# A change to a kernel

A Trainium2 kernel in Tile. Each change is traced through the code before it is run; then its result is given, and at the end why.

## The inputs

From the reference program:

~~~python
D_MODEL = 1024
BATCH = 1
SEQ = 512
DEPTH = 2
N_A_LAYERS = DEPTH // 2
N_B_LAYERS = DEPTH - N_A_LAYERS
D_SSM = D_MODEL
SSM_GROUP = 16
N_GROUPS = D_SSM // SSM_GROUP
STATE = 64
N_HEADS = 16
HEAD_DIM = 64
D_ATT = N_HEADS * HEAD_DIM
D_FF = 2816
CONV_W = 3
Q_BLOCK = 128
EPS = 1e-6
DT_MIN = 1e-3
DT_MAX = 1e-1
kernel_name = "yoco_s5_stickbreaking_convffn"
_drawn_inputs = setup_inputs
def setup_inputs(seed: int = 0) -> dict:
    key = jax.random.key(seed)
    ks = jax.random.split(key, 24)
    f32 = jnp.float32
    nrm = lambda k, shape, s: jax.random.normal(k, shape, f32) * s
    n_idx = jnp.arange(STATE, dtype=f32)
    return {
        "x": jax.random.normal(ks[0], (BATCH, SEQ, D_MODEL), f32),
        "norm_mix": 1.0 + nrm(ks[1], (DEPTH, D_MODEL), 0.02),
        "norm_ffn": 1.0 + nrm(ks[2], (DEPTH, D_MODEL), 0.02),
        "norm_kv": 1.0 + nrm(ks[3], (D_MODEL,), 0.02),
        "norm_final": 1.0 + nrm(ks[4], (D_MODEL,), 0.02),
        "ssm_w_in": nrm(ks[5], (N_A_LAYERS, D_MODEL, D_SSM), D_MODEL ** -0.5),
        "ssm_a_re": -0.5 * jnp.exp(nrm(ks[6], (N_A_LAYERS, N_GROUPS, STATE), 0.05)),
        "ssm_a_im": math.pi * n_idx + nrm(ks[7], (N_A_LAYERS, N_GROUPS, STATE), 0.01),
        "ssm_log_dt": jax.random.uniform(ks[8], (N_A_LAYERS, N_GROUPS), f32,
                                         minval=math.log(DT_MIN), maxval=math.log(DT_MAX)),
        "ssm_b_re": nrm(ks[9], (N_A_LAYERS, N_GROUPS, STATE, SSM_GROUP), (2 * SSM_GROUP) ** -0.5),
        "ssm_b_im": nrm(ks[10], (N_A_LAYERS, N_GROUPS, STATE, SSM_GROUP), (2 * SSM_GROUP) ** -0.5),
        "ssm_c_re": nrm(ks[11], (N_A_LAYERS, N_GROUPS, SSM_GROUP, STATE), (2 * STATE) ** -0.5),
        "ssm_c_im": nrm(ks[12], (N_A_LAYERS, N_GROUPS, SSM_GROUP, STATE), (2 * STATE) ** -0.5),
        "ssm_d": nrm(ks[13], (N_A_LAYERS, N_GROUPS, SSM_GROUP), 1.0),
        "ssm_w_glu": nrm(ks[14], (N_A_LAYERS, D_SSM, 2 * D_MODEL), D_SSM ** -0.5),
        "kv_w": nrm(ks[15], (D_MODEL, 2 * D_ATT), D_MODEL ** -0.5),
        "attn_w_q": nrm(ks[16], (N_B_LAYERS, D_MODEL, D_ATT), D_MODEL ** -0.5),
        "attn_w_o": nrm(ks[17], (N_B_LAYERS, D_ATT, D_MODEL), D_ATT ** -0.5),
        "ffn_w_up": nrm(ks[18], (DEPTH, D_MODEL, 2 * D_FF), D_MODEL ** -0.5),
        "ffn_conv_w": nrm(ks[19], (DEPTH, CONV_W, 1, D_FF), CONV_W ** -0.5),
        "ffn_conv_b": nrm(ks[20], (DEPTH, D_FF), 0.01),
        "ffn_w_down": nrm(ks[21], (DEPTH, D_FF, D_MODEL), D_FF ** -0.5),
    }
def setup_inputs(seed=0):
    import zlib
    import numpy as np
    out = dict(_drawn_inputs(seed))
    spreads = {}
    factors = {'norm_mix': 5.397,
     'norm_ffn': 2.792,
     'norm_kv': 5.365,
     'norm_final': 2.871,
     'ssm_a_re': 8.0,
     'ssm_b_re': 3.203,
     'ssm_b_im': 3.168,
     'ssm_c_re': 3.215,
     'ssm_c_im': 3.161,
     'ffn_conv_b': 8.0}
    for name, (base, spread) in spreads.items():
        noise = np.random.default_rng([zlib.crc32(name.encode()), seed]).standard_normal(out[name].shape)
        drawn = base * np.exp(spread * noise) if base else spread * noise
        out[name] = __import__('jax').numpy.asarray(drawn.astype(out[name].dtype))
    for name, factor in factors.items():
        out[name] = (out[name] * factor).astype(out[name].dtype)
    return out
~~~

## The kernel

This version passes the check below. Parts that the changes do not touch are left out, as marked.

~~~python
from contextlib import ExitStack
import concourse.bass as bass
import concourse.tile as tile
from concourse import mybir
from concourse._compat import with_exitstack
F32 = mybir.dt.float32
F32R = mybir.dt.float32r
I32 = mybir.dt.int32
AF = mybir.ActivationFunctionType
ALU = mybir.AluOpType
MUL, ADD, SUB, MAX, MIN = ALU.mult, ALU.add, ALU.subtract, ALU.max, ALU.min
PSUM = bass.MemoryType.PSUM
DRAM = bass.MemoryType.DRAM
P = 128
S = 512
KT = 8
NH = 16
FT = 22
FF_CHUNKS = ((0, 8), (8, 15), (15, 22))
EPS = 1e-6
AW = 22
MAGIC = 12582912.0
NMIX0, NFFN0, NKV, NMIX1, NFFN1, NFIN = range(6)
def bc(ap, axis, shape):
    return ap.unsqueeze(axis).to_broadcast(shape)
@with_exitstack
def trunk(ctx: ExitStack, tc: tile.TileContext, A, out):
    nc = tc.nc
    V, SC, PE, GP = nc.vector, nc.scalar, nc.tensor, nc.gpsimd
    const = ctx.enter_context(tc.tile_pool(name="const", bufs=1))
    wp = ctx.enter_context(tc.tile_pool(name="wp", bufs=3))
    tp = ctx.enter_context(tc.tile_pool(name="tp", bufs=42))
    sm = ctx.enter_context(tc.tile_pool(name="sm", bufs=2))
    ps = ctx.enter_context(tc.tile_pool(name="ps", bufs=8, space=PSUM))
    dr = ctx.enter_context(tc.tile_pool(name="dr", bufs=3, space=DRAM))
    def T(name, dt=F32):
        return tp.tile([P, S], dt, tag="t", name=name)
    def B(name):
        return ps.tile([P, S], F32, tag="b", name=name)
    def mm(o, lhsT, rhs, start, stop):
        PE.matmul(o, lhsT=lhsT, rhs=rhs, start=start, stop=stop, skip_group_check=True)
    def stt(o, a, s, b, op0, op1, eng=None):
        (eng or V).scalar_tensor_tensor(out=o, in0=a, scalar=s, in1=b, op0=op0, op1=op1)
    def tt(o, a, b, op, eng=None):
        (eng or V).tensor_tensor(out=o, in0=a, in1=b, op=op)
    def ts(o, a, s1, s2=None, op0=MUL, op1=None):
        if s2 is None:
            V.tensor_scalar(out=o, in0=a, scalar1=s1, scalar2=None, op0=op0)
        else:
            V.tensor_scalar(out=o, in0=a, scalar1=s1, scalar2=s2, op0=op0, op1=op1)
    x = const.tile([P, KT, S], F32, name="x")
    for k in range(KT):
        nc.sync.dma_start(out=x[:, k], in_=A["xT"][:, k])
    cst = const.tile([P, 6, KT], F32, name="gn")
    nc.scalar.dma_start(out=cst, in_=A["gn"])
    ident = const.tile([P, P], F32, name="ident")
    nc.scalar.dma_start(out=ident, in_=A["ident"])
    ones = const.tile([P, P], F32, name="ones")
    GP.memset(ones, 1.0)
    def gcol(i, k):
        return cst[:, i, k:k + 1]
    def load_split(src, cols, gain=None, name="w"):
        raw = wp.tile([P, 8 * P], F32, tag="raw", name=name + "r", bufs=4)[:, :cols * P]
        nc.sync.dma_start(out=raw, in_=src)
        if gain is not None:
            r3 = raw.rearrange("p (k n) -> p k n", n=P)
            tt(r3, r3, bc(cst[:, gain, :], 2, [P, KT, P]), MUL)
        hi = wp.tile([P, 8 * P], F32R, tag="hi", name=name + "h")[:, :cols * P]
        lo = wp.tile([P, 8 * P], F32R, tag="lo", name=name + "l")[:, :cols * P]
        SC.copy(out=hi, in_=raw)
        tt(lo, raw, hi, SUB)
        return hi, lo
    def gemm(bank, w, xs, first=True, last=True):
        hi, lo = w
        n = len(xs)
        for k, (xh, xl) in enumerate(xs):
            c = slice(k * P, (k + 1) * P)
            mm(bank, hi[:, c], xh, first and k == 0, False)
            mm(bank, hi[:, c], xl, False, False)
            mm(bank, lo[:, c], xh, False, last and k == n - 1)
    def split_x(k, gain, perm=False):
        xk = x[:, k]
        h, l = T("xh", F32R), T("xl", F32R)
        ho, lo_ = h, l
        if perm:
            xk = xk.rearrange("p (c j) -> p j c", j=8)
            ho = h.rearrange("p (j c) -> p j c", j=8)
            lo_ = l.rearrange("p (j c) -> p j c", j=8)
        if gain is None:
            SC.copy(out=ho, in_=xk)
            tt(lo_, xk, ho, SUB)
        else:
            SC.activation(out=ho, in_=xk, func=AF.Copy, scale=gcol(gain, k))
            stt(lo_, xk, gcol(gain, k), ho, MUL, SUB)
        return h, l
    class Stat:
        def __init__(self):
            self.acc = None
        def add(self, k):
            sq = T("sq")
            SC.activation(out=sq, in_=x[:, k], func=AF.Square)
            if self.acc is None:
                self.acc = sq
            else:
                tt(self.acc, self.acc, sq, ADD)
        def finish(self):
            b = B("stat")
            for i in range(4):
                mm(b[:, i:i + 1], self.acc[:, i * P:(i + 1) * P], ones[:, 0:1], True, True)
            v = sm.tile([P, 4], F32, name="sv")
            ts(v, b[:, 0:4], 1.0 / 1024.0, EPS, MUL, ADD)
            it = sm.tile([P, 4], I32, name="si")
            ts(it, v.bitcast(I32), 1, op0=ALU.logical_shift_right)
            f = sm.tile([P, 4], F32, name="sf")
            V.tensor_copy(out=f, in_=it)
            yi = sm.tile([P, 4], I32, name="sy")
            ts(yi, f, -1.0, 1597463007.0, MUL, ADD)
            r = sm.tile([P, 4], F32, name="sr0")
            V.tensor_copy(out=r, in_=yi.bitcast(F32))
            for n in range(3):
                q = sm.tile([P, 4], F32, name="sq2")
                tt(q, r, r, MUL)
                stt(q, q, -0.5, v, MUL, MUL)
                r2 = sm.tile([P, 4], F32, name=f"sr{n + 1}")
# ... lines 125 to 127 left out
            dg3 = dg.rearrange("p (a c) -> p a c", c=P)
            tt(dg3, bc(ident, 1, [P, 4, P]), bc(r, 2, [P, 4, P]), MUL)
            b2 = B("rbp")
            mm(b2, ones, dg, True, True)
            rb = T("rb")
            SC.copy(out=rb, in_=b2)
            return rb, r
    def s5(xs, rb, st_next):
        with tc.tile_pool(name="s5", bufs=1) as sp, ExitStack() as wctx:
            def L(name, shape, bufs=None, dt=F32):
                return sp.tile([P] + shape, dt, name=name, **({"bufs": bufs} if bufs else {}))
# ... lines 139 to 143 left out
            def T16(name):
                return T(name).rearrange("p (a h) -> p a h", h=16)
            br, bi, ci = T16("br"), T16("bi"), T16("ci")
            cr = L("cr", [32, 16])
# ... lines 148 to 151 left out
            pp = pctx.enter_context(tc.tile_pool(name="s5p", bufs=1))
            def s32(dt=F32):
                cnt[0] += 1
                return pp.tile([P, 32], dt, name=f"q{cnt[0]}")
            def op2(a, b, op):
                o = s32()
                tt(o, a, b, op)
                return o
            def exp_acc(z):
                zc, k, r, p = s32(), s32(), s32(), s32()
# ... lines 162 to 173 left out
                stt(o, p, 1.0, e.bitcast(F32), ADD, MUL)
                return o
            dt = exp_acc(ldt)
            mag = exp_acc(op2(are, dt, MUL))
# ... lines 178 to 220 left out
            def cmul(xr, xi, yr, yi, o_r, o_i, tmp):
                ta, tb = tmp
                tt(ta, xr, yr, MUL)
                tt(tb, xi, yi, MUL)
                tt(o_r, ta, tb, SUB)
                tt(ta, xr, yi, MUL)
                tt(tb, xi, yr, MUL)
                tt(o_i, ta, tb, ADD)
# ... lines 229 to 276 left out
            for half in range(2):
                hp = slice(16 * half, 16 * half + 16)
                tbh = tb[:, :, hp]
                for lv in range(6):
                    n = 1 << lv
                    sh = [P, 2, 16, n]
                    q1, q2 = (wp.tile([P, 8 * P], F32, tag="raw", name="tq", bufs=4)
# ... lines 284 to 290 left out
            sp2 = wctx.enter_context(tc.tile_pool(name="s5w", bufs=2))
            def v4(t, a=4):
                return t.rearrange("p (a b) -> p a b", a=a)
            sh8 = [P, 4, 8, 16]
            def v5(t):
                return t.rearrange("p (a e h) -> p a e h", a=4, e=8)
            ys = []
            for n in range(KT):
# ... lines 299 to 305 left out
                us = dr.tile([8, 16, 8, 64], F32, tag="us", name="us")
# ... lines 307 to 324 left out
                kx = sp2.tile([P, 240], F32, name="kx")
# ... lines 326 to 328 left out
                ksc = dr.tile([8, 16, 240], F32, tag="ks", name="ks")
                nc.sync.dma_start(out=ksc.rearrange("g h k -> (g h) k"), in_=kx)
                mt8 = sp2.tile([P, 8, 128], F32, name="m8")
# ... lines 332 to 343 left out
                for b_ in (bnr, bni):
# ... lines 345 to 347 left out
                    bt = T("bts")
                    SC.copy(out=bt, in_=pb)
                    bts.append(bt)
                vb = B("v")
                vb4 = vb.rearrange("p (r q c) -> p r q c", r=2, q=4)
                for ri in range(2):
                    for q in range(4):
                        for g2 in range(2):
                            mm(vb4[64 * g2:64 * g2 + 64, ri, q],
                               v4(bts[ri])[:, q, 64 * g2:64 * g2 + 64], u83[:, g2 * 4 + q], True, True)
                tc_, ts_ = tb[:, 0, pr].rearrange("p q c -> p (q c)"), tb[:, 1, pr].rearrange("p q c -> p (q c)")
                sh2 = [P, 2, 256]
                p1, p2 = T("p1"), T("p2")
                a1, a2 = v4(p1, 2), v4(p2, 2)
                tt(a1, v4(vb, 2), bc(tc_, 1, sh2), MUL)
                tt(a2, v4(vb, 2), bc(ts_, 1, sh2), MUL)
                wv = T("wv")
                tt(wv[:, 0:256], a1[:, 0], a2[:, 1], ADD)
                tt(wv[:, 256:512], a1[:, 1], a2[:, 0], SUB)
                rv = T("rv")
                m_ = sp2.tile([P, 256], F32, name="mt")
                m4 = v4(m_)
                GP.tensor_copy(out=m4, in_=bc(mg8[:, pr], 2, [P, 4, 64]))
                GP.memset(m4[:, :, 0:1].rearrange("p q o -> p (q o)"), 0.0)
                for ri in range(2):
                    c = slice(256 * ri, 256 * ri + 256)
                    V.tensor_tensor_scan(out=rv[:, c], data0=m_, data1=wv[:, c], initial=0.0, op0=MUL, op1=ADD)
                p1, p2 = T("p1"), T("p2")
                a1, a2 = v4(p1, 2), v4(p2, 2)
                tt(a1, v4(rv, 2), bc(tc_, 1, sh2), MUL)
                tt(a2, v4(rv, 2), bc(ts_, 1, sh2), MUL)
                xv = T("xv")
                xv4 = xv.rearrange("p (r q c) -> p r q c", r=2, q=4)
                GP.memset(xv4[:, :, :, 0:1].rearrange("p r q o -> p (r q) o"), 0.0)
                r1 = p1.rearrange("p (r q c) -> p r q c", r=2, q=4)
                r2_ = p2.rearrange("p (r q c) -> p r q c", r=2, q=4)
                tt(xv4[:, 0, :, 1:64], r1[:, 0, :, 0:63], r2_[:, 1, :, 0:63], SUB)
                tt(xv4[:, 1, :, 1:64], r1[:, 1, :, 0:63], r2_[:, 0, :, 0:63], ADD)
                yb = B("y")
                yb3 = v4(yb)
                for q in range(4):
                    for g2 in range(2):
                        mm(yb3[64 * g2:64 * g2 + 64, q], u83[:, g2 * 4 + q], mt8[:, 2 * q + g2], q == 0, False)
                for q in range(4):
                    for ri, cm in ((0, cmr), (1, cmn)):
                        for g2 in range(2):
                            rows = slice(64 * g2, 64 * g2 + 64)
                            mm(yb3[rows, q], xv4[rows, ri, q], v4(cm)[rows, q], False, ri == 1)
                y8 = T("y8")
                SC.activation(out=y8.rearrange("p (j q h) -> p q j h", q=4, j=8),
                              in_=yb.rearrange("p (q j h) -> p q j h", q=4, j=8), func=AF.Gelu_apprx_tanh)
                yt = B("yt")
                yt3 = v4(yt, 8)
                for j in range(8):
                    for g2 in range(2):
                        rows = slice(64 * g2, 64 * g2 + 64)
                        mm(yt3[rows, j], y8[rows, 64 * j:64 * j + 64], ident[rows, rows], True, True)
                yh, yl = T("yh", F32R), T("yl", F32R)
                SC.copy(out=yh, in_=yt)
                tt(yl, yt, yh, SUB)
                ys.append((yh, yl))
        for n in range(KT):
            wv_ = load_split(A["w_glu"][n, 0], 8, name="wv")
            bv = B("glv")
            gemm(bv, wv_, ys)
            wg_ = load_split(A["w_glu"][n, 1], 8, name="wg")
            bg = B("glg")
            gemm(bg, wg_, ys)
            sg = T("sg")
            SC.activation(out=sg, in_=bg, func=AF.Sigmoid)
            tt(sg, bv, sg, MUL)
            xn = x[:, n].rearrange("p (c j) -> p j c", j=8)
            tt(xn, xn, sg.rearrange("p (j c) -> p j c", j=8), ADD)
            st_next(n)
    def ffn(layer, xs, rb, st_next):
        cw = const.tile([P, FT, 4], F32, name=f"cw{layer}")
        nc.scalar.dma_start(out=cw, in_=A["conv"][layer])
        for ci, (f0, f1) in enumerate(FF_CHUNKS):
            acts = []
            for f in range(f0, f1):
                wg = load_split(A["w_up"][layer, f, 0], 8, name="wg")
                bg = B("fg")
                gemm(bg, wg, xs)
                wu = load_split(A["w_up"][layer, f, 1], 8, name="wu")
                bu = B("fu")
                gemm(bu, wu, xs)
                g = T("g")
                tt(g, bg, rb, MUL)
                acc = T("acc")
                SC.activation(out=acc, in_=g, func=AF.Identity, scale=cw[:, f, 2:3], bias=cw[:, f, 3:4])
                stt(acc[:, 1:], g[:, :S - 1], cw[:, f, 1:2], acc[:, 1:], MUL, ADD)
                stt(acc[:, 2:], g[:, :S - 2], cw[:, f, 0:1], acc[:, 2:], MUL, ADD)
                s = T("s")
                SC.activation(out=s, in_=acc, func=AF.Silu)
                u = T("u")
                tt(u, bu, rb, MUL)
                tt(u, u, s, MUL)
                ah, al = T("ah", F32R), T("al", F32R)
                SC.copy(out=ah, in_=u)
                tt(al, u, ah, SUB)
                acts.append((ah, al))
            for n in range(KT):
                w = load_split(A["w_dn"][layer, n][:, f0 * P:f1 * P], f1 - f0, name="wd")
                bd = B("fd")
                gemm(bd, w, acts)
                tt(x[:, n], x[:, n], bd, ADD)
                if ci == len(FF_CHUNKS) - 1:
                    st_next(n)
    def attention(xs, rb, rtok, st_next):
        with tc.tile_pool(name="at", bufs=1) as ap:
            tri = ap.tile([P, P], F32R, name="tri")
            onr = ap.tile([P, P], F32R, name="onr")
            idr = ap.tile([P, P], F32R, name="idr")
            mkr = ap.tile([P, P], F32R, name="mkr")
            for t, n in ((tri, "ntri"), (onr, "nones"), (idr, "ident"), (mkr, "mask")):
                raw = T("cr")
                nc.scalar.dma_start(out=raw[:, 0:P], in_=A[n])
                V.tensor_copy(out=t, in_=raw[:, 0:P])
            lnexp = tc.keep_in_program_order(SC.preload_act_table_set("natural_log_exp_and_others"))
            def W2(name, dt=F32):
                return ap.tile([P, S], dt, tag="aw", name=name, bufs=AW)
            def proj_kq(pair):
                res = []
                for nm, gain, sc in (("w_k", NKV, 1.0), ("w_q", NMIX1, 0.125)):
                    w = load_split(A[nm][pair], 8, gain=gain, name=nm)
                    b = B(nm)
                    gemm(b, w, xs)
                    t = T("kq")
                    stt(t, b, sc, rb, MUL, MUL)
                    h, l = T("kqh", F32R), T("kql", F32R)
                    SC.copy(out=h, in_=t)
                    tt(l, t, h, SUB)
                    res.append((h, l))
                    yield res
            def proj_v(pair):
                w = load_split(A["w_v"][pair], 8, gain=NKV, name="w_v")
                b = B("v")
                vv = ap.tile([P, 4, 2, P], F32R, tag="vv", name="vv", bufs=2)
                for half in range(2):
                    for i in (2 * half, 2 * half + 1):
                        c = slice(i * P, i * P + P)
                        for k, (xh, xl) in enumerate(xs):
                            kc = slice(k * P, k * P + P)
                            mm(b[:, c], xh[:, c], w[0][:, kc], i == 0 and k == 0, False)
                            mm(b[:, c], xh[:, c], w[1][:, kc], False, False)
                            mm(b[:, c], xl[:, c], w[0][:, kc], False, k == KT - 1)
                    if half == 1:
                        t = T("vt")
                        t3 = t.rearrange("p (i n) -> p i n", n=P)
                        tt(t3, b.rearrange("p (i n) -> p i n", n=P), bc(rtok, 2, [P, 4, P]), MUL)
                        for e in range(2):
                            hp = slice(64 * e, 64 * e + 64)
                            lp = slice(64 - 64 * e, 128 - 64 * e)
                            src = t3[:, :, 64 * e:64 * e + 64]
                            SC.copy(out=vv[:, :, e, hp], in_=src)
                            tt(vv[:, :, e, lp], src, vv[:, :, e, hp], SUB)
                    yield vv
            width = {0: 512, 1: 384, 2: 256, 3: 128}
            place = {0: (2, 0), 1: (0, 0), 3: (0, 384), 2: (1, 0)}
            banks = ((512, (1, 3)), (256, (2,)), (512, (0,)))
            class Head:
                def __init__(self, e, res, ot):
                    self.e, self.res, self.ot = e, res, ot
                    self.rows = slice(64 * e, 64 * e + 64)
                def at(self, kb, skip=0):
                    i, c0 = place[kb]
                    return self.z[i][:, c0 + skip * P:c0 + width[kb]]
                def scores(self):
                    (kh, kl), (qh, ql) = self.res["kq"]
                    rows = self.rows
                    self.z = [B(f"z{i}") for i in range(3)]
                    for kb in (1, 3, 2, 0):
                        o = self.at(kb)
                        kc = slice(kb * P, kb * P + P)
                        q = slice(kb * P, S)
                        mm(o, kh[rows, kc], qh[rows, q], kb != 3, False)
                        mm(o, kh[rows, kc], ql[rows, q], False, False)
                        mm(o, kl[rows, kc], qh[rows, q], False, False)
                        mm(o[:, 0:P], idr, mkr, False, False)
                def softplus(self):
                    ts_ = [W2("t")[:, :wd] for wd, _ in banks]
                    zs = [z[:, :wd] for z, (wd, _) in zip(self.z, banks)]
                    with tc.issue_after(lnexp.ins):
                        for t, z in zip(ts_, zs):
                            SC.activation(out=t, in_=z, func=AF.Abs)
                        for t in ts_:
                            SC.activation(out=t, in_=t, func=AF.Exp, scale=-1.0)
                        for t in ts_:
                            SC.activation(out=t, in_=t, func=AF.Ln, bias=1.0)
                    self.L = []
                    for t, z, (wd, _) in zip(ts_, zs, banks):
                        stt(t, z, 0.0, t, MAX, ADD)
                        lh, ll = W2("lh", F32R), W2("ll", F32R)
                        V.tensor_copy(out=lh[:, :wd], in_=t)
                        tt(ll[:, :wd], t, lh[:, :wd], SUB)
                        self.L.append((lh, ll))
                def cumulate(self):
                    for i, (wd, kbs) in enumerate(banks):
                        for kb in kbs:
                            c0 = place[kb][1]
                            for l in self.L[i]:
                                src = l[:, c0:c0 + width[kb]]
                                mm(self.at(kb), tri, src, False, False)
                                for k0 in range(kb):
                                    mm(self.at(k0, kb - k0), onr, src, False, False)
                def weights(self):
                    self.w = []
                    for z, (wd, _) in zip(self.z, banks):
                        w, wh, wl = W2("w"), W2("wh", F32R), W2("wl", F32R)
                        with tc.issue_after(lnexp.ins):
                            SC.activation(out=wh[:, :wd], in_=z[:, :wd], func=AF.Exp)
                            SC.activation(out=w[:, :wd], in_=z[:, :wd], func=AF.Exp)
                        tt(wl[:, :wd], w[:, :wd], wh[:, :wd], SUB)
                        self.w.append((wh, wl))
                def values(self):
                    ob = B("ob")
                    first = True
                    for i, (wd, kbs) in enumerate(banks):
                        for kb in kbs:
                            c0 = place[kb][1]
                            for wx in self.w[i]:
                                mm(ob[:, kb * P:S], self.res["v"][:, kb, self.e], wx[:, c0:c0 + width[kb]],
                                   first, kb == 0)
                                first = False
                    e, rows = self.e, self.rows
                    tl = W2("ol")
                    lrows = slice(64 - 64 * e, 128 - 64 * e)
                    SC.copy(out=tl[rows], in_=ob[lrows])
                    tt(self.ot[rows], ob[rows], tl[rows], ADD)
            def dense(pair):
                res = {}
                if pair >= 8:
                    for _ in range(4):
                        yield res
                    return
                kq, v = proj_kq(pair), proj_v(pair)
                for g, nm in ((kq, "kq"), (kq, "kq"), (v, "v"), (v, "v")):
                    res[nm] = next(g)
                    yield res
            for res in dense(0):
                pass
            os_ = []
            def new_heads(res):
                ot = T("o")
                os_.append(ot)
                return [Head(e, res, ot) for e in range(2)]
            heads = new_heads(res)
            heads[0].scores()
            heads[0].softplus()
            for pair in range(8):
                filler = dense(pair + 1)
                for e in range(2):
                    cur = heads[e]
                    if e == 0:
                        nxt = heads[1]
                        nxt.scores()
                    elif pair < 7:
                        nheads = new_heads(res)
                        nxt = nheads[0]
                        nxt.scores()
                    else:
                        nxt = None
                    cur.cumulate()
                    cur.weights()
                    if nxt is not None:
                        nxt.softplus()
                    res = next(filler)
                    cur.values()
                    res = next(filler)
                if pair < 7:
                    heads = nheads
            osp = []
            for ot in os_:
                oh, ol = T("oh", F32R), T("ol", F32R)
                SC.copy(out=oh, in_=ot)
                tt(ol, ot, oh, SUB)
                osp.append((oh, ol))
        for n in range(KT):
            w = load_split(A["w_o"][n], 8, name="wo")
            b = B("wo")
            gemm(b, w, osp)
            tt(x[:, n], x[:, n], b, ADD)
            st_next(n)
    class Next:
        def __init__(self, gain, split=True):
            self.st, self.gain, self.xs, self.split = Stat(), gain, [], split
        def __call__(self, n):
            self.st.add(n)
            if self.split:
                self.xs.append(split_x(n, self.gain))
    n0 = Next(NMIX0, split=False)
    xs = []
    for k in range(KT):
        n0(k)
        xs.append(split_x(k, NMIX0, perm=True))
    rb, _ = n0.st.finish()
    stages = A.get("stages", 4)
    nx = Next(NFFN0)
    s5(xs, rb, nx)
    if stages > 1:
        rb, _ = nx.st.finish()
        n2 = Next(None)
        ffn(0, nx.xs, rb, n2)
        if stages > 2:
            rb, rtok = n2.st.finish()
            n3 = Next(NFFN1)
            attention(n2.xs, rb, rtok, n3)
            if stages > 3:
                rb, _ = n3.st.finish()
                n4 = Next(None, split=False)
                ffn(1, n3.xs, rb, n4)
                rb, _ = n4.st.finish()
                for k in range(KT):
                    y = T("yo")
                    stt(y, x[:, k], gcol(NFIN, k), rb, MUL, MUL)
                    nc.sync.dma_start(out=out[:, k], in_=y)
                return
    for k in range(KT):
        nc.sync.dma_start(out=out[:, k], in_=x[:, k])
def _arrays(i):
    import numpy as np
    def units(w):
        k, n = w.shape
        return w.reshape(k // P, P, n // P, P).transpose(2, 1, 0, 3).reshape(n // P, P, k)
    def perm(n):
        return np.arange(n).reshape(8, 4, 2, 16).transpose(0, 2, 1, 3).reshape(-1)
    def states(a):
        return a.reshape(32, 2, 64, -1).transpose(1, 2, 0, 3).reshape(P, 32, -1)
    g = np.stack([i["norm_mix"][0], i["norm_ffn"][0], i["norm_kv"], i["norm_mix"][1], i["norm_ffn"][1], i["norm_final"]])
    pm = perm(1024)
    a = {}
    a["xT"] = i["x"][0].T.reshape(KT, P, S).transpose(1, 0, 2)
    a["gn"] = g.reshape(6, KT, P).transpose(2, 0, 1)
    a["w_in"] = units(i["ssm_w_in"][0][:, pm])
    wg = i["ssm_w_glu"][0][pm]
    a["w_glu"] = np.stack([units(wg[:, :1024]), units(wg[:, 1024:])], 1)
    a["a_re"] = states(i["ssm_a_re"][0])[:, :, 0]
    a["a_im"] = states(i["ssm_a_im"][0])[:, :, 0]
    a["ldt"] = states(np.broadcast_to(i["ssm_log_dt"][0][:, None], (64, 64)))[:, :, 0]
    a["b_re"] = states(i["ssm_b_re"][0])
    a["b_im"] = states(i["ssm_b_im"][0])
    a["c_re"] = states(i["ssm_c_re"][0].transpose(0, 2, 1))
    a["c_im"] = states(i["ssm_c_im"][0].transpose(0, 2, 1))
    a["sd"] = i["ssm_d"][0].reshape(8, P).T
    a["eye16"] = np.tile(np.eye(16, dtype=np.float32), (8, 1))
    a["ident"] = np.eye(P, dtype=np.float32)
    a["ntri"] = -np.tril(np.ones((P, P), np.float32))
    a["nones"] = -np.ones((P, P), np.float32)
    a["mask"] = np.tril(np.ones((P, P), np.float32)) * np.float32(-1e30)
    a["w_k"] = units(i["kv_w"][:, :1024])
    a["w_v"] = units(i["kv_w"][:, 1024:])
    a["w_q"] = units(i["attn_w_q"][0])
    a["w_o"] = units(i["attn_w_o"][0])
    up = i["ffn_w_up"]
    a["w_up"] = np.stack([np.stack([units(up[l][:, :2816]), units(up[l][:, 2816:])], 1) for l in range(2)])
    a["w_dn"] = np.stack([units(i["ffn_w_down"][l]) for l in range(2)])
    cv = np.concatenate([i["ffn_conv_w"][:, :, 0, :], i["ffn_conv_b"][:, None, :]], 1)
    a["conv"] = cv.reshape(2, 4, FT, P).transpose(0, 3, 2, 1)
    return {k: np.ascontiguousarray(v) for k, v in a.items()}
def kernel(**inputs):
    import numpy as _np
    import concourse.bacc as _bacc
    from concourse.bass_utils import run_bass_kernel_spmd as _run
    nc = _bacc.Bacc("TRN2", target_bir_lowering=False, num_devices=1)
    arrays, aps = {}, {}
    for name, a in _arrays({k: _np.asarray(v) for k, v in inputs.items()}).items():
        arrays[f"in_{name}"] = a
        aps[name] = nc.dram_tensor(f"in_{name}", a.shape, mybir.dt.from_np(a.dtype), kind="ExternalInput").ap()
    out = nc.dram_tensor("out_y", (P, KT, S), F32, kind="ExternalOutput").ap()
# ... lines 717 to 719 left out
    y = r.results[0]["out_y"]
    return _np.ascontiguousarray(y.transpose(1, 0, 2).reshape(1024, S).T)[None]
~~~

## The check

Each version is built for the chip and then run in the instruction-level simulator with its race detector on. The run must end, and the outputs must be finite and agree with the reference within bounds. A version can fail by a data race, a semaphore race, a deadlock, NaN or inf, wrong values, a read of memory that it has not written, or a refusal by the build. The simulator fills memory that was never written with NaN and refuses most reads of bytes that still belong to an earlier tile. Tile gives a tile its slot at its first write; tiles of one tag take their slots in the order in which the code first writes them, while other ready work may be reordered; a deadlock over slots is found when the kernel is built. The race detector takes semaphore waits and drains, with what follows from them, as order. Queue order serves between TensorE's matmuls and transposes, except in the row-tile case below; on another engine it does not order a compute instruction's write after an earlier compute instruction's read, whatever the distance. It also counts as data races, when nothing orders them, two engines on one PSUM bank and 32-partition quadrant, reads included; two matmuls from different row tiles of one tiling mode into one bank and quadrant; and two Pool instructions in which different Q7 cores both read or both write the same 16 partitions, the cores being counted from each operand's start partition. A wait on an engine's compute instruction covers its earlier compute instructions. Most reads of SBUF or PSUM bytes last written under another tensor's name are refused, padding included.

## Change 1, to the kernel above

~~~diff
--- before.py
+++ after.py
@@ -63,21 +63,24 @@
         raw = wp.tile([P, 8 * P], F32, tag="raw", name=name + "r", bufs=4)[:, :cols * P]
         nc.sync.dma_start(out=raw, in_=src)
         if gain is not None:
-            r3 = raw.rearrange("p (k n) -> p k n", n=P)
-            tt(r3, r3, bc(cst[:, gain, :], 2, [P, KT, P]), MUL)
+            i, ks = gain if isinstance(gain, tuple) else (gain, slice(0, KT))
+            g = cst[:, i, ks]
+            n = ks.stop - ks.start
+            r3 = raw.rearrange("p (k n) -> p k n", k=n)
+            tt(r3, r3, bc(g, 2, [P, n, 8 * P // n]), MUL)
         hi = wp.tile([P, 8 * P], F32R, tag="hi", name=name + "h")[:, :cols * P]
         lo = wp.tile([P, 8 * P], F32R, tag="lo", name=name + "l")[:, :cols * P]
         SC.copy(out=hi, in_=raw)
         tt(lo, raw, hi, SUB)
         return hi, lo
-    def gemm(bank, w, xs, first=True, last=True):
+    def gemm(bank, w, xs, k0=0, k1=KT):
         hi, lo = w
-        n = len(xs)
-        for k, (xh, xl) in enumerate(xs):
+        for k in range(k0, min(k1, len(xs))):
+            xh, xl = xs[k]
             c = slice(k * P, (k + 1) * P)
-            mm(bank, hi[:, c], xh, first and k == 0, False)
+            mm(bank, hi[:, c], xh, k == 0, False)
             mm(bank, hi[:, c], xl, False, False)
-            mm(bank, lo[:, c], xh, False, last and k == n - 1)
+            mm(bank, lo[:, c], xh, False, k == k1 - 1)
     def split_x(k, gain, perm=False):
         xk = x[:, k]
         h, l = T("xh", F32R), T("xl", F32R)
@@ -458,72 +461,84 @@
             tri = ap.tile([P, P], F32R, name="tri")
             onr = ap.tile([P, P], F32R, name="onr")
             idr = ap.tile([P, P], F32R, name="idr")
-            mkr = ap.tile([P, P], F32R, name="mkr")
-            for t, n in ((tri, "ntri"), (onr, "nones"), (idr, "ident"), (mkr, "mask")):
+            mkr = ap.tile([P, 2 * P], F32R, name="mkr")
+            for t, n, wd in ((tri, "ntri", P), (onr, "nones", P), (idr, "ident", P), (mkr, "mask", 2 * P)):
                 raw = T("cr")
-                nc.scalar.dma_start(out=raw[:, 0:P], in_=A[n])
-                V.tensor_copy(out=t, in_=raw[:, 0:P])
+                nc.scalar.dma_start(out=raw[:, 0:wd], in_=A[n])
+                V.tensor_copy(out=t, in_=raw[:, 0:wd])
             lnexp = tc.keep_in_program_order(SC.preload_act_table_set("natural_log_exp_and_others"))
             def W2(name, dt=F32):
                 return ap.tile([P, S], dt, tag="aw", name=name, bufs=AW)
             def proj_kq(pair):
-                res = []
+                kq[pair] = []
                 for nm, gain, sc in (("w_k", NKV, 1.0), ("w_q", NMIX1, 0.125)):
                     w = load_split(A[nm][pair], 8, gain=gain, name=nm)
                     b = B(nm)
-                    gemm(b, w, xs)
+                    gemm(b, w, xs, k1=4)
+                    yield
+                    gemm(b, w, xs, k0=4)
                     t = T("kq")
                     stt(t, b, sc, rb, MUL, MUL)
                     h, l = T("kqh", F32R), T("kql", F32R)
                     SC.copy(out=h, in_=t)
                     tt(l, t, h, SUB)
-                    res.append((h, l))
-                    yield res
-            def proj_v(pair):
-                w = load_split(A["w_v"][pair], 8, gain=NKV, name="w_v")
-                b = B("v")
-                vv = ap.tile([P, 4, 2, P], F32R, tag="vv", name="vv", bufs=2)
+                    kq[pair].append((h, l))
+                    yield
+            def proj_v(quad):
+                ws = [load_split(A["w_v"][quad, i], 8, name="w_v",
+                                 gain=(NKV, slice(4 * i, 4 * i + 4))) for i in range(2)]
+                vv = vvs[quad] = ap.tile([P, 4, 4, P], F32R, tag="vv", name="vv", bufs=2)
                 for half in range(2):
-                    for i in (2 * half, 2 * half + 1):
+                    b = B("v")
+                    for a in range(2):
+                        i = 2 * half + a
                         c = slice(i * P, i * P + P)
+                        o = b[:, 256 * a:256 * a + 256]
                         for k, (xh, xl) in enumerate(xs):
-                            kc = slice(k * P, k * P + P)
-                            mm(b[:, c], xh[:, c], w[0][:, kc], i == 0 and k == 0, False)
-                            mm(b[:, c], xh[:, c], w[1][:, kc], False, False)
-                            mm(b[:, c], xl[:, c], w[0][:, kc], False, k == KT - 1)
-                    if half == 1:
-                        t = T("vt")
-                        t3 = t.rearrange("p (i n) -> p i n", n=P)
-                        tt(t3, b.rearrange("p (i n) -> p i n", n=P), bc(rtok, 2, [P, 4, P]), MUL)
-                        for e in range(2):
-                            hp = slice(64 * e, 64 * e + 64)
-                            lp = slice(64 - 64 * e, 128 - 64 * e)
-                            src = t3[:, :, 64 * e:64 * e + 64]
-                            SC.copy(out=vv[:, :, e, hp], in_=src)
-                            tt(vv[:, :, e, lp], src, vv[:, :, e, hp], SUB)
-                    yield vv
+                            wh, wl = (t.rearrange("p (k n) -> p k n", n=256)[:, k % 4] for t in ws[k // 4])
+                            mm(o, xh[:, c], wh, a == 0 and k == 0, False)
+                            mm(o, xh[:, c], wl, False, False)
+                            mm(o, xl[:, c], wh, False, k == KT - 1)
+                        if a == 0:
+                            yield
+                    t = T("vt")
+                    tt(t.rearrange("p (i n) -> p i n", n=256), b.rearrange("p (i n) -> p i n", n=256),
+                       bc(rtok[:, 2 * half:2 * half + 2], 2, [P, 2, 256]), MUL)
+                    t5 = t.rearrange("p (i q e d) -> p i q e d", i=2, q=2, e=2)
+                    d5 = vv[:, 2 * half:2 * half + 2].rearrange("p i (q e) n -> p i q e n", e=2)
+                    for e in range(2):
+                        hp = slice(64 * e, 64 * e + 64)
+                        lp = slice(64 - 64 * e, 128 - 64 * e)
+                        src = t5[:, :, :, e]
+                        SC.copy(out=d5[:, :, :, e, hp], in_=src)
+                        tt(d5[:, :, :, e, lp], src, d5[:, :, :, e, hp], SUB)
+                    yield
+            kq, vvs = {}, {}
             width = {0: 512, 1: 384, 2: 256, 3: 128}
-            place = {0: (2, 0), 1: (0, 0), 3: (0, 384), 2: (1, 0)}
-            banks = ((512, (1, 3)), (256, (2,)), (512, (0,)))
+            place = {0: (2, 0), 3: (0, 0), 1: (0, 128), 2: (1, 0)}
+            banks = ((512, (3, 1)), (256, (2,)), (512, (0,)))
             class Head:
-                def __init__(self, e, res, ot):
-                    self.e, self.res, self.ot = e, res, ot
+                def __init__(self, pair, e, ot):
+                    self.pair, self.e, self.ot = pair, e, ot
                     self.rows = slice(64 * e, 64 * e + 64)
                 def at(self, kb, skip=0):
                     i, c0 = place[kb]
                     return self.z[i][:, c0 + skip * P:c0 + width[kb]]
                 def scores(self):
-                    (kh, kl), (qh, ql) = self.res["kq"]
+                    (kh, kl), (qh, ql) = kq[self.pair]
                     rows = self.rows
                     self.z = [B(f"z{i}") for i in range(3)]
-                    for kb in (1, 3, 2, 0):
+                    for kb in (3, 1, 2, 0):
                         o = self.at(kb)
                         kc = slice(kb * P, kb * P + P)
                         q = slice(kb * P, S)
-                        mm(o, kh[rows, kc], qh[rows, q], kb != 3, False)
+                        mm(o, kh[rows, kc], qh[rows, q], kb != 1, False)
                         mm(o, kh[rows, kc], ql[rows, q], False, False)
                         mm(o, kl[rows, kc], qh[rows, q], False, False)
-                        mm(o[:, 0:P], idr, mkr, False, False)
+                        if kb == 1:
+                            mm(self.z[0][:, 0:2 * P], idr, mkr, False, False)
+                        elif kb != 3:
+                            mm(o[:, 0:P], idr, mkr[:, 0:P], False, False)
                 def softplus(self):
                     ts_ = [W2("t")[:, :wd] for wd, _ in banks]
                     zs = [z[:, :wd] for z, (wd, _) in zip(self.z, banks)]
@@ -543,11 +558,11 @@
                         self.L.append((lh, ll))
                 def cumulate(self):
                     for i, (wd, kbs) in enumerate(banks):
-                        for kb in kbs:
-                            c0 = place[kb][1]
-                            for l in self.L[i]:
+                        for l in self.L[i]:
+                            mm(self.z[i][:, :wd], tri, l[:, :wd], False, False)
+                            for kb in kbs:
+                                c0 = place[kb][1]
                                 src = l[:, c0:c0 + width[kb]]
-                                mm(self.at(kb), tri, src, False, False)
                                 for k0 in range(kb):
                                     mm(self.at(k0, kb - k0), onr, src, False, False)
                 def weights(self):
@@ -563,10 +578,10 @@
                     ob = B("ob")
                     first = True
                     for i, (wd, kbs) in enumerate(banks):
-                        for kb in kbs:
+                        for kb in kbs[::-1]:
                             c0 = place[kb][1]
                             for wx in self.w[i]:
-                                mm(ob[:, kb * P:S], self.res["v"][:, kb, self.e], wx[:, c0:c0 + width[kb]],
+                                mm(ob[:, kb * P:S], vvs[self.pair // 2][:, kb, 2 * (self.pair % 2) + self.e], wx[:, c0:c0 + width[kb]],
                                    first, kb == 0)
                                 first = False
                     e, rows = self.e, self.rows
@@ -574,60 +589,68 @@
                     lrows = slice(64 - 64 * e, 128 - 64 * e)
                     SC.copy(out=tl[rows], in_=ob[lrows])
                     tt(self.ot[rows], ob[rows], tl[rows], ADD)
-            def dense(pair):
-                res = {}
-                if pair >= 8:
-                    for _ in range(4):
-                        yield res
-                    return
-                kq, v = proj_kq(pair), proj_v(pair)
-                for g, nm in ((kq, "kq"), (kq, "kq"), (v, "v"), (v, "v")):
-                    res[nm] = next(g)
-                    yield res
-            for res in dense(0):
+            def out_proj(n, k0, k1):
+                if k0 == 0:
+                    wos[n] = load_split(A["w_o"][n], 8, name="wo"), B("wo")
+                w, b = wos[n]
+                gemm(b, w, osp, k0=k0, k1=k1)
+            def stream():
+                for pair in range(1, 8):
+                    yield from proj_kq(pair)
+                    if pair % 2 == 0:
+                        yield from proj_v(pair // 2)
+                while at[0] < 14:
+                    yield
+                for k in range(7):
+                    split_o(k)
+                for n in range(2):
+                    out_proj(n, 0, 4)
+                    yield
+                    out_proj(n, 4, 7)
+                    yield
+                while True:
+                    yield
+            def split_o(k):
+                oh, ol = T("oh", F32R), T("ol", F32R)
+                SC.copy(out=oh, in_=os_[k])
+                tt(ol, os_[k], oh, SUB)
+                osp.append((oh, ol))
+            os_, osp, wos = [], [], {}
+            for _ in proj_kq(0):
                 pass
-            os_ = []
-            def new_heads(res):
-                ot = T("o")
-                os_.append(ot)
-                return [Head(e, res, ot) for e in range(2)]
-            heads = new_heads(res)
-            heads[0].scores()
-            heads[0].softplus()
-            for pair in range(8):
-                filler = dense(pair + 1)
-                for e in range(2):
-                    cur = heads[e]
-                    if e == 0:
-                        nxt = heads[1]
-                        nxt.scores()
-                    elif pair < 7:
-                        nheads = new_heads(res)
-                        nxt = nheads[0]
-                        nxt.scores()
-                    else:
-                        nxt = None
-                    cur.cumulate()
-                    cur.weights()
-                    if nxt is not None:
-                        nxt.softplus()
-                    res = next(filler)
-                    cur.values()
-                    res = next(filler)
-                if pair < 7:
-                    heads = nheads
-            osp = []
-            for ot in os_:
-                oh, ol = T("oh", F32R), T("ol", F32R)
-                SC.copy(out=oh, in_=ot)
-                tt(ol, ot, oh, SUB)
-                osp.append((oh, ol))
-        for n in range(KT):
-            w = load_split(A["w_o"][n], 8, name="wo")
-            b = B("wo")
-            gemm(b, w, osp)
-            tt(x[:, n], x[:, n], b, ADD)
-            st_next(n)
+            for _ in proj_v(0):
+                pass
+            at = [0]
+            fill = stream()
+            next(fill)
+            def head(i):
+                if i % 2 == 0:
+                    os_.append(T("o"))
+                return Head(i // 2, i % 2, os_[-1])
+            cur = head(0)
+            cur.scores()
+            cur.softplus()
+            for i in range(16):
+                at[0] = i
+                nxt = head(i + 1) if i < 15 else None
+                cur.cumulate()
+                cur.weights()
+                next(fill)
+                if nxt:
+                    nxt.scores()
+                    nxt.softplus()
+                next(fill)
+                cur.values()
+                next(fill)
+                cur = nxt
+            split_o(7)
+            for n in range(KT):
+                if n < 2:
+                    out_proj(n, 7, 8)
+                else:
+                    out_proj(n, 0, 8)
+                tt(x[:, n], x[:, n], wos[n][1], ADD)
+                st_next(n)
     class Next:
         def __init__(self, gain, split=True):
             self.st, self.gain, self.xs, self.split = Stat(), gain, [], split
@@ -693,9 +716,9 @@
     a["ident"] = np.eye(P, dtype=np.float32)
     a["ntri"] = -np.tril(np.ones((P, P), np.float32))
     a["nones"] = -np.ones((P, P), np.float32)
-    a["mask"] = np.tril(np.ones((P, P), np.float32)) * np.float32(-1e30)
+    a["mask"] = np.tile(np.tril(np.ones((P, P), np.float32)) * np.float32(-1e30), (1, 2))
     a["w_k"] = units(i["kv_w"][:, :1024])
-    a["w_v"] = units(i["kv_w"][:, 1024:])
+    a["w_v"] = i["kv_w"][:, 1024:].reshape(2, 4, P, 4, 256).transpose(3, 0, 2, 1, 4).reshape(4, 2, P, 1024)
     a["w_q"] = units(i["attn_w_q"][0])
     a["w_o"] = units(i["attn_w_o"][0])
     up = i["ffn_w_up"]
~~~

### Trace

**Step 1. Inventory, in diff order.**
- `load_split`: `gain` may be a tuple (row, slice). Touches the view `r3` and operand `cst`; tags `raw`, `hi`, `lo`.
- `gemm`: `first/last` become `k0/k1`; start at `k == 0`, stop at `k == k1 - 1`.
- Attention constants: `mkr` becomes [P, 256], and the DMA and copy widths follow `wd`.
- `proj_kq`: each bank is filled in two parts with a yield between; results go to `kq[pair]`.
- `proj_v`: works on a quad (two pairs), two weight tiles, one bank per half; `vv` becomes [P,4,4,P], 2 bufs.
- `place`, `banks`: key block 3 now sits at columns 0:128 of bank 0, block 1 at 128:512.
- `scores`, `cumulate`, `values`: start flags, merged mask, merged `tri` matmul, reversed block order, new `vv` index.
- Driver: `stream`, `out_proj`, `split_o`, and a 16-head loop with three `next(fill)` calls per head.
- Host: `mask` tiled to [128,256]; `w_v` laid out [4,2,P,1024].

**Step 2. Weights of V, host against chip.** `reshape(2, 4, P, 4, 256).transpose(3, 0, 2, 1, 4)` gives (quad, half of k, partition, k%4, column). `A["w_v"][quad, i]` is [128,1024], matching `raw`. For `i=1` the gain is `cst[:, NKV, 4:8]`, n=4, and the view is [P,4,256]; block kk gets gain 4+kk. In the matmul, k=5 picks `ws[1]`, block 1: the same row tile. An integer gain gives slice 0:8 and [P,8,128], as earlier. Indices agree.

**Step 3. `gemm` and its callers.** Does a stop at k=3 (`k1=4`) break the later k=4..7 matmuls? The Trainium skill's PSUM page says the last flag behaves as 0, and accumulation follows the written bits. `values` also issued `kb == 0` stops on `wh` and then accumulated `wl` in the kernel that passes. For `acts` of length 7, the range is 0..6 and stop is never set; `scores` sets no stop either, and its bank is read by `softplus`. The s5 call to `gemm` for `w_in` is left out.

**Step 4. `scores` bits.** The order is 3, 1, 2, 0. Block 3: start is True, `z0[:, 0:128]`, the bank's bits are cleared. Block 1: start False on `z0[:, 128:512]`; those bits are clear, so the first matmul overwrites and the next two add. Then `mm(self.z[0][:, 0:2 * P], idr, mkr)` adds one triangle to block 3 (0:128) and one to block 1's diagonal (128:256); both have bits set. Blocks 2 and 0 start their own banks and add `mkr[:, 0:P]`. All K=64 matmuls of one head use one row tile; `idr` uses K=128, another tiling mode. Head i+1 of the other row half writes newly granted banks, which are released only after the `weights` reads. Clean.

**Step 5. `cumulate`.** `mm(self.z[i][:, :wd], tri, l[:, :wd])` covers 512, 256, 512 columns; `lh`/`ll` are written over exactly `:wd`. The layout of `l` equals that of `z`. For kb=3: k0=0 goes to `z2[:,384:512]`, k0=1 to `z0[:,384:512]`, k0=2 to `z1[:,128:256]`, each 128 wide. For kb=1: k0=0 goes to `z2[:,128:512]`, 384 wide. Right blocks.

**Step 6. `values`.** `kbs[::-1]` gives (1,3), (2,), (0,). The first matmul starts on `ob[:,128:512]`; 3 and 2 add inside it; block 0 writes 0:512, overwriting 0:128 where bits are clear and adding elsewhere. Had 3 come first the result would be the same. Every column is written before the read.

**Step 7. `proj_v` output.** Half 1, a=0: token tile 2, columns 0:256, start clears. a=1: columns 256:512, bits clear, overwrite. The stream's yield lets other matmuls go between, but into other banks. `rtok[:, 2:4]` broadcasts to [P,2,256]. `t5` splits 256 columns into q, e, d=64; `d5[:, :, :, e, hp]` and `src` are both [P,2,2,64]. Over both halves every slot (i, q, e) has hi and lo written. The reader takes `[:, kb, 2*(pair%2)+e]`, which is token tile kb, q, e. Engines are ScalarE and VectorE from SBUF, legal.

**Step 8. Is each `kq` and `vv` traced before its use?** `proj_kq` yields 4 times, `proj_v` 4 times. Pair p's scores for head 2p happen after 6p-1 nexts. Pair 1 ends at 4 (needed 5); pair 2 at 8 (11); pair 3 at 16 (17); pair 4 at 20 (23); pair 5 at 28 (29); pair 6 at 32 (35); pair 7 at 40 (41). V quads end at 12, 24, 36; values of heads 4, 8, 12 come after 15, 27, 39. The tightest margin is one next, and it holds.

**Step 9. The output part of the stream.** Next 41 to 43 fall in i=13 and only yield. Next 44, i=14: `split_o(0..6)`; `os_[6]` had both halves written by values of heads 12 and 13. Nexts 44–47 give `out_proj` for n=0,1 over k 0:4 and 4:7, finishing in i=15. `split_o(7)` follows head 15's values, then k=7 completes both banks. No k is missed or doubled.

**Step 10. Slots and deadlock.** PSUM: three z of `cur` are last read in `weights`, ahead of `nxt.scores`; worst is three z, `ob`, one filler or two `wo`: at most 6 of 8. Tag `t`: xs 16, rb 1, kq up to 8, os 8, transients 2: 35 of 42. After next 40 xs is finished; osp 16 plus the next xs 16 plus a few stays below 42. Tag `hi`/`lo`: two V tiles plus one; later two `wo` plus one rotating of 3. `aw`: w/wh/wl 9, t 3, L 6, ol 1: 19 of 22. `vv`: quad 2 is first written about next 22 (i=6), after quad 0's last use at i=3; quad 3 (i=10 or 11) after quad 1's at i=7. No holder waits on a later first write.

**Step 11. SBUF bytes per partition.** `vv` grows by 8192, `mkr` by 512. Const: 16384+192+512+512+352+352=18304. `wp`: 40960. `tp`: 86016. `sm`: nine visible names, 64 bytes each, 576. `at`: 1536+1024+45056+16384=64000. The sum is 209856 against about 212,800 (about 208 KiB): about 3,000 bytes remain. Where `dg` is allocated is left out (`finish` is partly left out), so this is the closest margin.

**Step 12. Mask load and names.** `raw[:, 0:256]` is written by the DMA before the copy of the same 256 columns; `A["mask"]` is [128,256]. `kq`, `vvs`, `at`, `osp`, `wos` are bound before the generators that use them run. `self.at` is a method, apart from the list `at`.

**Step 13. Forecast.** No fault was found. The riskiest new access is the merged mask over two accumulation regions of bank 0, closed by `kb != 1` as the start flag with block 3 issued first. The remaining doubt is the 3 KiB of SBUF and the one-next margin of step 8, the second of which closes on the printed lines. The version should pass.

Verdict before the run: it passes the check (chance of passing: 87 in 100).

### Result

The version passed the check.

## Why change 1 passed

A near version read memory that it had not written, or went out of bounds:

~~~text
RuntimeError: Attempt to read data for sbuf tensor o_7285 (id: 1241) accessed memory that's potentially conflicting with
  - kqh_6503 (line 37, id: 1110)
~~~

From that version to this one:

~~~diff
--- before.py
+++ after.py
@@ -600,4 +600,6 @@
                     if pair % 2 == 0:
                         yield from proj_v(pair // 2)
+                while at[0] < 14:
+                    yield
                 for k in range(7):
                     split_o(k)
@@ -619,4 +621,5 @@
             for _ in proj_v(0):
                 pass
+            at = [0]
             fill = stream()
             next(fill)
@@ -629,4 +632,5 @@
             cur.softplus()
             for i in range(16):
+                at[0] = i
                 nxt = head(i + 1) if i < 15 else None
                 cur.cumulate()
~~~

The output projection is started inside the head loop, so the place most easily broken is `split_o(6)`, which reads all of `os_[6]` while its two heads finish at different trips. The gate `while at[0] < 14:` with `at[0] = i` keeps it right.

The projections make 7·4 + 3·4 = 40 yields. One `next(fill)` comes before the loop and each trip makes three, so trip 13 holds calls 41, 42 and 43. Call 41 precedes `cur.values()` of head 13, whose rows 64:128 of the pair-6 tile are not yet written. Without the gate, call 41 runs `split_o(k)` for all seven tiles, and `os_[6]` has only head 12's rows 0:64.

The near version's message fits: a read of an `o` tile meets bytes of `kqh`, an earlier user of tag `t`. The message does not name the pair; pair 6 follows from the count, since both heads of the other six tiles have written them by call 41. With the gate, calls 41 to 43 only yield and call 44 comes in trip 14, after head 13's values. The refusal rule, a read of bytes still belonging to an earlier tile, comes from the check and its message; the order comes from the code.

On a chip. No chip run of this version is shown, and a pass in the simulator leaves that open.

The trace in hindsight. Step 9 decided it: calls 41 to 43 "only yield", call 44 falls in i=14, and `os_[6]` by then has both halves; recounted, this holds. Step 13 ranked the merged mask, the 3 KiB of SBUF and the one-call margin of step 8 as the main risks, and did not name the gate that the near version lacked.

Step 11's sum recounts to 209856 bytes with about 3,000 left, but rested on the left-out allocation of `dg`; the pass settles that the build found room. It also settles that the slots of step 10 do not deadlock, though not the counts given there. The `w_in` call in step 3 stayed unseen.

To carry over. When a generator's work is spread over a loop by counted `next` calls, count the call at which each consumer first runs, and check that every part of the tile it reads, here both row halves, has been written in program order by then.
